# A change to a kernel

A Trainium2 kernel in raw Bass. Each change is traced through the code before it is run; then its result is given, and at the end why.

## The inputs

From the reference program:

~~~python
D_MODEL = 1024
BATCH = 1
SEQ = 128
DEPTH = 2
DEC_BATCH = 1
DEC_SEQ = 256
PAST_LEN = 128
GRID_W = 64
C_CONV = 256
CONV_W = 31
C_FNO = 256
FNO_GROUPS = 4
FNO_GW = C_FNO // FNO_GROUPS
N_HEADS = 8
HEAD_DIM = 64
C_RWKV = N_HEADS * HEAD_DIM
G_RANK = 128
W_RANK = 64
A_RANK = 64
N_DIR = 2
N_BRANCH = 3
D_FF = 2816
N_EXPERTS = 8
TOP_K = 2
D_FF_E = 1408
N_DENSE = (DEPTH + 1) // 2
N_MOE = DEPTH // 2
RMS_EPS = 1e-6
LN_EPS = 1e-5
GN_EPS = 64e-5
OFF_CONV = 0
OFF_FNO = OFF_CONV + 2 * C_CONV
OFF_RWKV = OFF_FNO + C_FNO
N_SHIFT = 3 * C_RWKV + G_RANK + N_DIR * (W_RANK + A_RANK)
OFF_GATE = OFF_RWKV + N_SHIFT
D_IN = OFF_GATE + N_BRANCH * D_MODEL
kernel_name = "hybrid_conv_fnet_rwkv7_diffusion_step"
~~~

The reference program's inputs, by name, type and shape:

~~~text
x_prompt: float32 [1, 128, 1024]
x_sample: float32 [1, 256, 1024]
state_rwkv: float32 [1, 2, 2, 8, 64, 64]
c: float32 [1, 1024]
c_ctx: float32 [1024]
norm1: float32 [2, 1024]
norm2: float32 [2, 1024]
w_ada: float32 [2, 1024, 6144]
b_ada: float32 [2, 6144]
w_in: float32 [2, 1024, 5760]
dw_w: float32 [2, 31, 256]
dw_b: float32 [2, 256]
conv_ln_g: float32 [2, 256]
conv_ln_b: float32 [2, 256]
w_conv_out: float32 [2, 256, 1024]
w_fno_out: float32 [2, 256, 1024]
shift_mu: float32 [2, 1920]
g_up: float32 [2, 128, 512]
dec_w0: float32 [2, 2, 512]
dec_up: float32 [2, 2, 64, 512]
iclr_a0: float32 [2, 2, 512]
iclr_up: float32 [2, 2, 64, 512]
k_k: float32 [2, 512]
k_a: float32 [2, 512]
r_k: float32 [2, 8, 64]
gn_g: float32 [2, 512]
gn_b: float32 [2, 512]
w_rwkv_out: float32 [2, 512, 1024]
w_o: float32 [2, 1024, 1024]
ffn_w_gate: float32 [1, 1024, 2816]
ffn_w_up: float32 [1, 1024, 2816]
ffn_w_down: float32 [1, 2816, 1024]
w_router: float32 [1, 1024, 8]
b_router: float32 [1, 8]
moe_w_gate: float32 [1, 8, 1024, 1408]
moe_w_up: float32 [1, 8, 1024, 1408]
moe_w_down: float32 [1, 8, 1408, 1024]
final_norm: float32 [1024]
~~~

## The kernel

This version passes the check below. Parts that the changes do not touch are left out, as marked.

~~~python
from contextlib import ExitStack
import numpy as np
import concourse.bass as bass
from concourse import mybir
P = 128
DM, DEPTH = 1024, 2
TP, TS = 128, 256
T = TP + TS
SEG = ((0, TP), (TP, T))
KD = DM // P
GRID, CONV_W = 64, 31
CC, CF, CR = 256, 256, 512
# ... lines 13 to 18 left out
LEVELS = 5
NZ = 15
OFF_Z, OFF_G = 768, 2688
DFF, KF = 2816, 22
BRANCHES = (1, 0, 2)
# ... lines 24 to 30 stand in the diff
E_PIECES += [("moe_w_down", k, 1, 0, DM) for k in range(KE - 1)]
E_PIECES += [("moe_w_down", KE - 1, 1, h * DM // 2, DM // 2) for h in range(2)]
NPC = len(E_PIECES)
E_RAW, E_PARTS = NPC // 2, 4
E_AHEAD = E_PARTS - 1
# ... lines 36 to 41 stand in the diff
FILL = 4
F32R = mybir.dt.float32r
I32 = mybir.dt.int32
U32 = mybir.dt.uint32
ALU = mybir.AluOpType
ACT = mybir.ActivationFunctionType
AX = mybir.AxisListType
def tables():
    i = np.arange(P)
    out = {}
    out["ident"] = np.eye(P)
    out["ones"] = np.ones((P, P))
# ... lines 54 to 59 stand in the diff
    c = np.arange(HD)
    ang = 2 * np.pi * (np.outer(c, c) % HD) / HD
    for name, m in (("dft_c", np.cos(ang)), ("dft_s", np.sin(ang))):
        out[name] = np.kron(np.eye(2), m)
    for name, n in (("p", TP), ("s", TS)):
        t = np.arange(n)
        ang = 2 * np.pi * (np.outer(t, t) % n) / n
        scale = 1.0 / np.sqrt(n * HD)
        both = np.stack([np.cos(ang), -np.sin(ang)]) * scale
        out["time_" + name] = both.reshape(2, n // P, P, n).transpose(2, 1, 0, 3).reshape(P, -1)
    s, t = np.arange(C)[:, None], np.arange(C)[None, :]
    both = []
    for strict in (s < t, s > t):
        incl = strict | (s == t)
        both.append(np.concatenate([strict, incl, strict, incl], 1))
    out["pair_mask"] = np.tile(np.concatenate(both, 1), (2, 1))
    lev = []
    for m in range(LEVELS):
        b = 1 << m
        low = (s // (2 * b) == t // (2 * b)) & (s // b > t // b)
        lev += [low, low.T]
    out["level_mask"] = np.tile(np.concatenate(lev, 1), (2, 1))
# ... lines 82 to 88 stand in the diff
        at[k] = (n, v.shape[1])
        n += v.shape[1]
    return at, n
VEC = {
    "A": (("dw_w", 62), ("dw_b", 2), ("conv_ln_g", 2), ("conv_ln_b", 2), ("norm1", 8), ("norm2", 8)),
# ... lines 94 to 97 left out
R_CW, R_RK, R_CNT, R_SL, R_FL, R_PS, R_JL, R_TM = 180, 252, 276, 284, 356, 372, 388, 408
# ... lines 99 to 115 left out
def e_transposes(pe, s, transpose, psum, eprod, i, c):
# ... lines 117 to 120 left out
    for k in range(kn):
        last = transpose(psum[6 + c % 2][:, k * P:(k + 1) * P], eprod[:, (k0 + k) * P:(k0 + k + 1) * P])
# ... lines 123 to 129 left out
def e_rest(eng, s, e_raw, e_w, i, n):
    _, _, kn, _, w = E_PIECES[n % NPC]
    eng.wait_ge(s("e_rounded"), i * NPC + n + 1)
    wr, wl = (p[:, 0:kn * w] for p in e_w[n % E_PARTS])
    eng.tensor_tensor(wl, e_raw[n % E_RAW][:, 0:kn * w], wr.bitcast(F32), ALU.subtract).then_inc(s("e_rest"), 1)
def build(nc, dram, outs, marks):
    yp, ys, new_state = outs
    tcol, ncols = table_columns()
    with ExitStack() as ctx:
# ... lines 139 to 141 left out
        psum = [ctx.enter_context(nc.psum_tensor(f"bank{i}", [P, 512], F32)) for i in range(8)]
        used = {}
        def cut(name, start, n):
            used[name] = (start, start + n)
            assert start + n <= TOTAL, (name, start + n)
            return nc.alloc_sbuf_tensor_at(name, [P, n], F32, offset=base + 4 * start, align_bytes=4)[:, :]
        def parts(name, w, k, *starts):
            return [nc.alloc_sbuf_tensor_at(f"{name}_{part}", [P, k * w], F32R, offset=base + 4 * start, align_bytes=4)[:, :]
                    .rearrange("p (k t) -> p k t", k=k) for part, start in zip(("rounded", "rest"), starts)]
# ... lines 151 to 153 left out
        first = cut("first", o, n_first); o += n_first
# ... lines 155 to 193 left out
        agn1 = cut("agn1", used["BK"][0], NM * T)
# ... lines 195 to 197 left out
        xin = cut("xin", o, 3 * DM).rearrange("p (j d) -> p j d", j=3)
# ... lines 199 to 209 left out
        ada_at = {(l, g): cut(f"ada{l}_{g}", o + 512 * (g - 1) if g else used["adas"][0], 512)
# ... lines 211 to 218 left out
        assert ffn_at + (KF + 6) * T <= used["tok"][0] and used["kk"][1] - used["z"][0] >= KF * T
        ROUTER = TOTAL - 64 - NE
        assert o <= ROUTER, o
        wrt = cut("wrt", ROUTER, 64).rearrange("p (k e) -> p k e", k=KD)
        brt = cut("brt", ROUTER + 64, NE)
        at_ = lambda name: used[name][0]
        merged = [cut(f"merged{k}", at_("Tt") + (4 + k) * T if k < 4 else at_("kk") + (k - 4) * T, T) for k in range(KD)]
        h_parts = {
            "z": parts("h1", T, KD, at_("AR"), at_("BK")),
            "gate": parts("hg", T, KD, at_("AR"), at_("tok")),
            "ffn": parts("h2", T, KD, at_("tok"), at_("vtok")),
            "merged": parts("merged", T, KD, at_("z"), at_("z") + KD * T),
            "prod": parts("prod", T, KF, at_("z"), ffn_at),
        }
        assert at_("z") + 2 * KD * T <= used["cvT"][1]
        NSLOT = 3
        w_parts = [parts(f"weights{i}", P, 4, at_("St") + 1024 * i, at_("St") + 1024 * i + 512) for i in range(NSLOT)]
        branch_parts = [parts("fnp", T, 2, at_("low"), used["cq"][1]), parts("cvp", T, 2, at_("hT"), at_("hT") + 2 * T),
                        parts("yp", T, NM, at_("hT") + 4 * T, at_("Y"))]
        ring_r = [parts(f"ring{i}", 2 * SLOT // 4, 2, at_(f"ring{i}"))[0].rearrange("p a b -> p (a b)") for i in range(RING)]
# ... lines 239 to 253 stand in the diff
        rt_i = rt[:, 560:600].bitcast(I32)
# ... lines 255 to 261 stand in the diff
        BELOW_NORM = min(n for n in range(E_RAW) if used[f"e_raw{n}"][1] > used["sq"][0])
        assert used["e_raw0"][0] >= used["z"][0] + 2 * KD * T
        def tab(name):
            a, n = tcol[name]
            return first[:, a:a + n] if name in FIRST else second[:, a - n_first:a - n_first + n]
        ident, ones, heads, before, iota = (tab(k) for k in ("ident", "ones", "heads", "before", "iota"))
        pair_mask = tab("pair_mask").rearrange("p (d w) -> p d w", d=2)
        level_mask = tab("level_mask").rearrange("p (l w) -> p l w", l=2 * LEVELS)
        time_p = tab("time_p").rearrange("p (j k n) -> p j k n", j=1, k=2)
        time_s = tab("time_s").rearrange("p (j k n) -> p j k n", j=2, k=2)
        eps = {v: tab("eps")[:, i:i + 1] for i, v in enumerate((1e-6, 1e-5, 64e-5))}
# ... lines 273 to 276 left out
                for name, n in VEC[g]:
                    vat[name, l] = (2 * l + gi, r)
                    r += n
        def v(name, l, i=0, n=1):
            g, r = vat[name, l]
# ... lines 282 to 287 stand in the diff
                self.h, self.n = ctx.enter_context(nc.semaphore(name)), 0
        def sem(name):
            if name not in sems:
                sems[name] = Sem(name)
            return sems[name]
        def at(name, *key):
            return sem(name).h, marks.get((name,) + key, 1)
        class Counts:
            def __init__(self, steps):
                self.steps = steps
            def up(self, name, *key, by=1):
                s = sem(name)
                s.n += by
                marks[(name,) + key] = s.n
                if by == 1:
                    self.last = (s.h, s.n)
                return s.h, by
            def step(self):
                return self.up(self.steps)
            def read(self, *job):
                name = f"bank_free{marks.get(('bank',) + job, 0)}"
                self.last = at(name, *job)
                return sem(name).h, 1
# ... lines 311 to 318 left out
        def drained(*job):
            return at(f"bank_free{marks.get(('bank',) + job, 0)}", *job)
# ... lines 321 to 323 left out
        def add(key, src, last):
            blocks.append((key, src, last))
        def halves(key, w, c0, n, last):
            for half in range(2):
                add(key + (half,), cols(w, c0, n, 4 * half), last)
        def add_ada(l, chunks):
            for i in chunks:
                for half in range(2):
                    for j in range(2):
                        add(("ada", l, i, half, j), cols(dram["w_ada"][l], 512 * i + 256 * j, 256, 4 * half), ("ada", l, i, half))
        add_ada(0, range(4))
        for l in range(DEPTH):
# ... lines 336 to 342 left out
            for b in BRANCHES:
                w, k = (("w_conv_out", 2), ("w_fno_out", 2), ("w_rwkv_out", 4))[b]
                for i in range(4):
                    add(("bw", l, b, i, 0), cols(dram[w][l], 256 * i, 256, 0, k), ("br", l, b, 2 * i + 1))
                    halves(("gate", l, b, i), dram["w_in"][l], OFF_G + DM * b + 256 * i, 256, ("gate", l, b, 2 * i + 1))
# ... lines 348 to 395 left out
        def _(sp):
            S = Counts("sync_step")
            for n, (key, (src, k, w), last) in enumerate(blocks):
                if key[0] == "z" and key[2:] == (4, 0):
# ... lines 400 to 402 left out
                    for i, src_ in enumerate((dram["dec_up"][l].rearrange("d r c -> (d r) c"),
                                              dram["iclr_up"][l].rearrange("d r c -> (d r) c"), dram["g_up"][l])):
                        sp.dma_start(low[:, i, :], src_).then_inc(*S.up("low_in", l, by=16))
# ... lines 406 to 414 left out
                sp.dma_start(dst, src).then_inc(*S.up(f"block_in{n % RING}", *key, by=16))
            sp.wait_ge(*at("x_parts", "merged", DEPTH - 1, 3))
            def expert_weights(e, job):
                for n, (name, k0, kn, c0, w) in enumerate(E_PIECES):
                    if job is None and n == BELOW_NORM:
                        sp.wait_ge(*at("h2_ready", DEPTH - 1))
                    if n >= E_RAW and job is None:
                        sp.wait_ge(sem("e_rest").h, n - E_RAW + 1)
                    elif n >= E_RAW:
                        sp.wait_ge(sem("e_rest").h, job * NPC + n - E_RAW + 1)
                    elif job is not None:
                        sp.wait_ge(sem("e_rest").h, (job - 1) * NPC + n - E_RAW + NPC + 1)
                    src = dram[name][0, e].rearrange("(k p) n -> p k n", p=P)[:, k0:k0 + kn, c0:c0 + w]
                    dst = e_raw[n % E_RAW][:, 0:kn * w].rearrange("p (k n) -> p k n", k=kn)
                    sp.dma_start(dst, src).then_inc(sem(e_landed(n)).h, 16)
            expert_weights(0, None)
            sp.wait_ge(*at("jobs_ready"))
# ... lines 432 to 435 left out
            for n in range(E_AHEAD):
                sp.sem_inc(sem(e_landed(n)).h, 16)
            sp.wait_ge(sem("out_stored").h, 16 * 7)
        @block.tensor
        def _(pe):
# ... lines 441 to 456 left out
            def transpose(out, src, n=P):
                return pe.transpose(out, src, ident[0:n, 0:n])
            def mm(out, lhsT, rhs, start, stop):
                return pe.matmul(out, lhsT, rhs, start=start, stop=stop)
# ... lines 461 to 555 left out
            for l in range(DEPTH):
# ... lines 557 to 609 left out
                for m in range(NM):
# ... lines 611 to 614 left out
                    mm(b[:, 0:T], tab("spread")[g, :], ksq[g, 0, :], True, True).then_inc(*E.fill("kkn", l, m))
# ... lines 616 to 863 left out
            s = lambda name: sem(name).h
            pe.sem_inc(s("e_used"), 2)
# ... lines 866 to 870 left out
            def turn_tokens(ks):
                for k in ks:
                    b = begin("htok", k, use=HTOK_BANK[k])
# ... lines 874 to 876 left out
                    last.then_inc(*E.fill("htok", k))
            def h2_pair(g):
                return sem("h2_ready").h, marks.get(("h_even", DEPTH - 1, 1, g), 1)
# ... lines 880 to 886 left out
            for g in range(4):
                pe.wait_ge(*at("h_odd", DEPTH - 1, 1, g))
                pe.wait_ge(*h2_pair(g))
                for k in (2 * g, 2 * g + 1):
                    last = mm(logit[0:NE, 0:T], wrt[:, k, :], hT[:, k, :], k == 0, k == KD - 1)
            last.then_inc(*E.fill("logit"))
            pe.sem_inc(s("e_used"), E_PARTS - 2)
            turn_tokens(range(1))
            b = begin("logit_turned", use=2)
            for j in range(3):
                last = pe.transpose(b[:, j * NE:(j + 1) * NE], lgT[0:NE, j * P:(j + 1) * P], ident[0:NE, 0:NE])
# ... lines 898 to 903 left out
            ch = rt[:, 0:24]
            mm(b[:, 0:24], before, ch, True, False)
            mm(b[:, 8:24], ones, ch[:, 0:16], False, False)
            mm(b[:, 16:24], ones, ch[:, 0:8], False, False)
            for i in range(3):
                last = mm(b[:, 24:32], ones, ch[:, i * NE:(i + 1) * NE], False, i == 2)
# ... lines 910 to 912 left out
            def e_piece(i, n, x, k_out):
                _, k0, kn, _, w = E_PIECES[n]
                pe.wait_ge(s("e_rest"), i * NPC + n + 1)
                wr, wl = e_w[n % E_PARTS]
                for k in range(kn):
                    for c0 in range(0, w, 512):
                        cols_ = slice(k * w + c0, k * w + min(w, c0 + 512))
# ... lines 920 to 924 left out
                last.then_inc(s("e_used"), 1)
            def gather(h, part):
                for j in range(3):
                    last = mm(psum[2 + h][:, :], sel[:, j, :], hT_parts[part][:, j, h * 512:(h + 1) * 512],
# ... lines 929 to 946 stand in the diff
                    pe.wait_ge(s("e_ey"), i * 2 + 2)
                if n_ >= 2:
                    pe.wait_ge(s("e_sc_done"), i * 6 + n_ - 1)
                cols_ = slice(half * 512, (half + 1) * 512)
# ... lines 951 to 954 left out
            pe.wait_ge(s("e_sel"), 1)
            for h in range(2):
                gather(h, 0)
            for k in range(6):
# ... lines 959 to 965 stand in the diff
                pe.wait_ge(s("e_hG"), i * 2 + 2)
                for c in range(3):
                    pe.wait_ge(s("e_prod"), i * 3 + 3 + (1 if c == 2 else 0))
                    if c == 2:
                        slots(i)
                    for n in range(c * CHUNK_PIECES, (c + 1) * CHUNK_PIECES):
                        which = int(E_PIECES[n][0] == "moe_w_up")
# ... lines 973 to 978 stand in the diff
                        e_transposes(pe, s, transpose, psum, eprod, i, c - 1)
                for n in range(3 * CHUNK_PIECES, NPC):
# ... lines 981 to 999 stand in the diff
                    for k in range(4):
                        gate_col = mods[:, DEPTH - 1, 40 + 4 * half + k, t:t + 1].broadcast_to([P, P])
                        last = mm(psum[2 * t + half][:, k * P:(k + 1) * P], gate_col, ident, True, True)
            last.then_inc(*E.up("gate_rows"))
            for n_ in range(6):
                scatter(njobs, n_)
        @block.scalar
        def _(act):
            E = Counts("act_step")
            a = act.activation
            for i, name in enumerate(("c_ctx", "c")):
                act.dma_start(crow[8 * i:8 * i + 8, :], flat(dram[name]).rearrange("(r c) -> r c", c=P))\
                    .then_inc(*E.up("crow_in", by=16))
            act.dma_start(first, dram["tables"][:, 0:n_first]).then_inc(*E.up("first_in", by=16))
            for j in range(3):
                src = dram["x_prompt"][0] if j == 0 else dram["x_sample"][0][(j - 1) * P:j * P, :]
                act.dma_start(xin[:, j, :], src).then_inc(*E.up("x_in", by=16))
            def rows_in(l):
                for g in (2 * l, 2 * l + 1):
                    r = 0
                    for name, n in VEC["AB"[g % 2]]:
                        act.dma_start(rows[r:r + n, g, :], flat(dram[name][l]).rearrange("(r c) -> r c", c=P))\
                            .then_inc(*E.up(f"rows_in{l}", by=16))
                        r += n
            def load_state(l):
                sti = st_in.rearrange("p (h k) -> p h k", h=NH)
                for d in range(2):
                    act.dma_start(sti[64 * d:64 * d + 64, :, :], dram["state_rwkv"][0, l, d].rearrange("h v k -> v h k"))\
                        .then_inc(*E.up("st_in", l, by=16))
            def vectors(l):
                act.wait_ge(*filled("vec", l))
                for g in (2 * l, 2 * l + 1):
                    n = sum(r for _, r in VEC["AB"[g % 2]])
                    ins = a(vec[:, g, 0:n], bank("vec", l)[:, g * P:g * P + n], ACT.Copy)
# ... lines 1034 to 1040 left out
            for k in range(KD):
                act.wait_ge(*filled("xt", k))
                a(xT[:, k, :], bank("xt", k)[:, 0:T], ACT.Copy).then_inc(*E.read("xt", k))
            def ada_copies(l, groups):
                for g in groups:
                    act.wait_ge(*at("block_used", "ada", l, 4 * g + 3, 1))
                    a(ada_at[l, g], psum[4 + g][:, :], ACT.Copy).then_inc(*E.up("ada_copied", l, g))
# ... lines 1048 to 1067 left out
            def convert(n):
# ... lines 1069 to 1076 left out
                a(w_parts[n % NSLOT][0], raw, ACT.Copy).then_inc(*E.up("rounded_ready", *key))
# ... lines 1078 to 1089 left out
            def rounded(phase, l, g, src):
                a(h_parts[phase][0][:, 2 * g:2 * g + 2, :], src, ACT.Copy).then_inc(*E.up("x_rounded", phase, l, g))
            s = lambda name: sem(name).h
            def e_round(i, n0, n1):
                for n in range(n0, n1):
                    _, _, kn, _, w = E_PIECES[n % NPC]
                    act.wait_ge(s("e_used"), i * NPC + n + 1)
                    if n % NPC < E_AHEAD:
                        act.wait_ge(s(e_landed(n % NPC)), i * 16 + 16 * (n // NPC + 1))
                    elif n % E_RAW < E_AHEAD:
                        act.wait_ge(s(e_landed(n)), i * 16 + 16)
                    else:
                        act.wait_ge(s(e_landed(n)), i * (16 * NPC // E_RAW) + 16 * (n // E_RAW + 1))
                    a(e_w[n % E_PARTS][0][:, 0:kn * w], e_raw[n % E_RAW][:, 0:kn * w], ACT.Copy).then_inc(s("e_rounded"), 1)
# ... lines 1104 to 1119 left out
            for l in range(DEPTH):
                squares(l)
                if l == 0:
# ... lines 1123 to 1131 left out
                    act.dma_start(second, dram["tables"][:, n_first:ncols]).then_inc(*E.up("second_in", by=16))
                    act.dma_start(wrt, dram["w_router"][0].rearrange("(k p) e -> p k e", p=P)).then_inc(*E.up("router_in", by=16))
                    act.dma_start(brt, dram["b_router"].broadcast_to([P, NE])).then_inc(*E.up("router_in", by=16))
# ... lines 1135 to 1140 left out
                for m in range(NZ):
                    ahead("z", l, m)
                    act.wait_ge(*filled("z", l, m))
                    a(z[:, m, :], bank("z", l, m)[:, 0:T], ACT.Copy).then_inc(*E.read("z", l, m))
# ... lines 1145 to 1206 left out
                for m in range(2):
                    act.wait_ge(*filled("fno2", l, m))
                    a(fnT[:, m, :], bank("fno2", l, m)[:, 0:T], ACT.Copy).then_inc(*E.read("fno2", l, m))
                exps(0)
                for d in range(2):
                    if d == 1:
                        ada_copies(l, (1, 2))
                    for cp in range(NCP):
                        for i in range(3 if d == 0 else 2):
                            act.wait_ge(*filled("tok", l, d, cp, i))
                            dst = tok[:, i, cp, :] if i < 2 else vtok[:, cp, :]
                            a(dst, bank("tok", l, d, cp, i)[:, :], ACT.Copy).then_inc(*E.read("tok", l, d, cp, i))
# ... lines 1219 to 1224 left out
                    for lev in range(1, LEVELS + 1):
                        for u in range(NCP):
# ... lines 1227 to 1230 left out
                            a(Xs[n % 2], bank("X", l, d, lev, u)[:, :], ACT.Copy).then_inc(*E.read("X", l, d, lev, u))
# ... lines 1232 to 1234 left out
                    for i, step in enumerate(steps(d)):
# ... lines 1236 to 1239 left out
                        a(Wb[i % 2][q, :], bank("W", l, d, i)[q, :], ACT.Copy).then_inc(*E.read("W", l, d, i))
# ... lines 1241 to 1243 left out
                    if d == 0:
                        low_sigmoids(1, 0, range(2, NM))
                        low_sigmoids(1, 1, range(NM))
                        for cp in range(NCP):
# ... lines 1248 to 1250 left out
                            a(Y[:, cp, :], bank("Y", l, d, cp)[:, :], ACT.Copy).then_inc(*E.read("Y", l, d, cp))
# ... lines 1252 to 1256 left out
                    a(so, bank("sf", l, d)[0:64, :], ACT.Copy).then_inc(*E.read("sf", l, d))
                    act.wait_ge(*E.latest())
                    act.dma_start(new_state[0, l, d].rearrange("h v k -> v h k"), so.rearrange("p (h k) -> p h k", h=NH))\
                        .then_inc(*E.up("out_stored", "state", l, d, by=16))
                def branch_rounded(pos, src, g=0):
                    a(branch_parts[pos][0][:, 2 * g:2 * g + 2, :], src, ACT.Copy).then_inc(*E.up("branch_rounded", l, pos, g))
                def branch_convert(pos, m):
# ... lines 1264 to 1268 left out
                    a(high, raw, ACT.Copy).then_inc(*E.up("branch_high", l, pos, m))
# ... lines 1270 to 1276 left out
                for i in range(3 * KD):
# ... lines 1278 to 1317 left out
                    if b_ == 2 and m > 0:
                        act.wait_ge(*at("gated", l, 2, m - 1))
                        a(h_parts["merged"][0][:, m - 1, :], merged[m - 1], ACT.Copy).then_inc(*E.up("m_rounded", l, m - 1))
                act.wait_ge(*at("gated", l, 2, KD - 1))
                a(h_parts["merged"][0][:, KD - 1, :], merged[KD - 1], ACT.Copy).then_inc(*E.up("m_rounded", l, KD - 1))
# ... lines 1323 to 1335 left out
                if l == DEPTH - 1:
                    e_round(0, 0, 1)
                root(l, 1)
                if l == DEPTH - 1:
                    a(stat[:, 95:96], eps[1e-6], ACT.Sigmoid)
                    e_round(0, 1, 2)
                act.wait_ge(*at("modA_ready", l, 1))
                modulate(l, 1)
                if l % 2 == 0:
                    for m in range(KF + 1):
# ... lines 1346 to 1352 left out
                        if m > 0:
                            act.wait_ge(*drained("fu", l, m - 1))
                            a(h_parts["prod"][0][:, m - 1, :], fprod[(m - 1) % 3], ACT.Copy)\
# ... lines 1356 to 1361 left out
            for j in range(2):
                for half in range(2):
                    a(xtok[:, j, half * 512:(half + 1) * 512], bank("xtok", j, half)[:, :], ACT.Copy)\
                        .then_inc(*E.read("xtok", j, half))
            def round_tokens(ks):
                for k in ks:
                    act.wait_ge(*filled("htok", k))
                    flatk = hT_parts[0].rearrange("p j d -> p (j d)")[:, k * 512:(k + 1) * 512]
                    a(flatk, bank("htok", k)[:, :], ACT.Copy).then_inc(*E.up("htok_rounded", k))
            act.wait_ge(*at("out_stored", "state", DEPTH - 1, 1))
            e_round(0, 2, E_AHEAD)
            round_tokens(range(2))
            act.wait_ge(*at("chosen_ready"))
            for i in range(2):
# ... lines 1376 to 1391 stand in the diff
            act.wait_ge(*at("jobs_ready"))
            njobs = act.value_load(rt_i[0:1, 0:1], min_val=NE, max_val=NJOB)
            with act.Fori(0, njobs) as i:
                def e_turn(c):
                    act.wait_ge(s("e_pT_full"), i * 3 + c + 1)
                    src, dst, _ = e_turned(psum, eprodT, c)
                    a(dst, src, ACT.Copy).then_inc(s("e_pT"), 1)
                done = E_AHEAD
                for c, (c0, n) in enumerate(CHUNKS):
                    e_round(i, done, CHUNK_PIECES * (c + 1) + E_PARTS - 1)
                    done = CHUNK_PIECES * (c + 1) + E_PARTS - 1
                    act.wait_ge(s("e_used"), i * NPC + E_PARTS + CHUNK_PIECES * (c + 1))
                    act.wait_ge(s("e_prod"), i * 3 + 3 + c)
                    a(esig[:, 0:n], psum[2 * (c % 2)][:, 0:n], ACT.Sigmoid).then_inc(s("e_sig"), 1)
# ... lines 1406 to 1419 stand in the diff
                for half in range(2):
                    a(ey[0][:, half * 512:(half + 1) * 512], psum[4 + half][:, :], ACT.Copy, scale=wslot).then_inc(s("e_eyr"), 1)
            root_table()
            for j in range(3):
                act.wait_ge(*at("y_sum", j))
                a(htok[:, j, :], yacc[:, j, :], ACT.Square, accum_out=stat[:, 84 + j:85 + j]).then_inc(*E.up("y_squared", j))
                act.wait_ge(*at("y_squared", j))
                a(stat[:, 88 + j:89 + j], stat[:, 84 + j:85 + j], ACT.Sqrt, bias=eps[1e-6], scale=1.0 / DM)\
                    .then_inc(*E.up("y_root", j))
            for j in range(3):
                act.wait_ge(*at("y_ready", j))
                dst = yp[0] if j == 0 else ys[0][(j - 1) * P:j * P, :]
                act.dma_start(dst, yacc[:, j, :]).then_inc(*E.up("out_stored", "y", j, by=16))
        @block.vector
        def _(dve):
            E = Counts("dve_step")
            tt, ts, stt = dve.tensor_tensor, dve.tensor_scalar, dve.scalar_tensor_tensor
            M, A, SUB = ALU.mult, ALU.add, ALU.subtract
# ... lines 1438 to 1446 left out
            def normed(l, which, meanwhile=None):
# ... lines 1448 to 1454 left out
                for g in range(4):
# ... lines 1456 to 1465 left out
                    elif g == 2 and (which == 0 or l % 2 == 0):
                        rest("ffn" if which else "z", l, 1, hT[:, 2:4, :])
            def residual(job, l, gate, which):
                for m in range(KD):
# ... lines 1470 to 1478 left out
                    if job(m)[0] == "fdown":
                        if m < 4:
                            ins.then_inc(sem(f"bank_free{m}").h, 1)
# ... lines 1482 to 1513 left out
            for l in range(DEPTH):
# ... lines 1515 to 1584 left out
                def prep(d):
# ... lines 1586 to 1588 left out
                    for m in range(NM):
                        o_ = slice(m * T, (m + 1) * T)
                        dve.tensor_tensor_scan(tmp4[2][:, o_], tab("reset"), sg[:, o_], 0.0, M, A).then_inc(*E.step())
# ... lines 1592 to 1619 left out
                def later_decay():
                    for m in range(NM):
                        dve.wait_ge(*drained('low', l, 1, 0, m))
                        o_ = slice(m * T, (m + 1) * T)
                        dve.tensor_tensor_scan(cum1[:, o_], tab("reset"), dec1[:, o_], 0.0, M, A).then_inc(*E.step())
# ... lines 1625 to 1839 left out
            def group(a_, n, inner=NE):
                return rt[:, a_:a_ + n * inner].rearrange("p (j e) -> p j e", e=inner)
            lg = rt[:, R_LG:R_LG + 24]
            dve.wait_ge(*filled("logit"))
            dve.tensor_copy(lgT[0:NE, :], bank("logit")[0:NE, 0:T]).then_inc(*E.read("logit"))
            dve.wait_ge(*filled("logit_turned"))
            tt(group(R_LG, 3), bank("logit_turned")[:, 0:24].rearrange("p (j e) -> p j e", e=NE),
               brt.rearrange("p (j e) -> p j e", j=1).broadcast_to([P, 3, NE]), A).then_inc(*E.read("logit_turned"))
            dve.wait_ge(*E.latest())
            for j in range(3):
                dve.max(rt[:, R_MX + 8 * j:R_MX + 8 * j + 8], lg[:, 8 * j:8 * j + 8]).then_inc(*E.step())
            dve.wait_ge(*E.latest())
            mx = group(R_MX, 3)
            tt(rt[:, R_D:R_D + 3], mx[:, :, 0], mx[:, :, 1], SUB).then_inc(*E.step())
            for j in range(3):
                dve.max_index(rt[:, R_IX + 8 * j:R_IX + 8 * j + 8].bitcast(U32), rt[:, R_MX + 8 * j:R_MX + 8 * j + 8],
                                     lg[:, 8 * j:8 * j + 8]).then_inc(*E.step())
            dve.wait_ge(*E.latest())
            dve.tensor_copy(rt[:, R_IF:R_IF + 24], rt[:, R_IX:R_IX + 24].bitcast(U32)).then_inc(*E.step())
            dve.wait_ge(*E.latest())
            code8 = tab("code")[:, 0:NE]
            for i in range(2):
                tt(group(R_OH + 24 * i, 3), code8.rearrange("p (j e) -> p j e", j=1).broadcast_to([P, 3, NE]),
                   group(R_IF, 3)[:, :, i:i + 1].broadcast_to([P, 3, NE]), ALU.is_equal).then_inc(*E.step())
            dve.wait_ge(*E.latest())
            tt(rt[:, 0:24], rt[:, R_OH:R_OH + 24], rt[:, R_OH + 24:R_OH + 48], A).then_inc(*E.up("chosen_ready"))
            def token_rests(ks):
                for k in ks:
                    dve.wait_ge(*at("htok_rounded", k))
                    hi, lo = (p_.rearrange("p j d -> p (j d)")[:, k * 512:(k + 1) * 512] for p_ in hT_parts)
                    tt(lo, bank("htok", k)[:, :], hi.bitcast(F32), SUB).then_inc(*E.read("htok", k))
            token_rests(range(1))
            dve.wait_ge(*filled("rank"))
            rk = rt[:, R_RK:R_RK + 24]
            stt(rk, bank("rank")[:, 0:24], 1.0, rt[:, 0:24], A, M).then_inc(*E.step())
            cnt = rt[:, R_CNT:R_CNT + 8]
            dve.tensor_copy(cnt, bank("rank")[:, 24:32]).then_inc(*E.read("rank"))
            dve.wait_ge(*E.latest())
            by_slot = lambda a_: rt[:, a_:a_ + 72].rearrange("p (j t e) -> p j t e", j=3, t=3)
            for t in range(3):
                ts(by_slot(R_SL)[:, :, t, :], group(R_RK, 3), -1.0 - P * t, None, A).then_inc(*E.step())
            s = lambda name: sem(name).h
            def select_slots(code):
                for j in range(3):
                    ins = ts(sel[:, j, :], iota, rt[:, code(R_SL + 24 * j)], None, ALU.is_equal)
# ... lines 1885 to 1891 stand in the diff
            token_rests(range(1, 6))
            fl = rt[:, R_FL:R_FL + 16]
            for t in range(2):
                ts(fl[:, 8 * t:8 * t + 8], cnt, float(P * (t + 1)), None, ALU.is_gt).then_inc(*E.step())
            dve.wait_ge(*E.latest())
            dve.tensor_tensor_scan(rt[:, R_PS:R_PS + 16], ones[:, 0:16], fl, 0.0, M, A).then_inc(*E.step())
            dve.wait_ge(*E.latest())
            tt(rt[:, R_PS:R_PS + 16], rt[:, R_PS:R_PS + 16], fl, M).then_inc(*E.step())
            jl = rt[:, R_JL:R_JL + 17]
            dve.wait_ge(*E.latest())
            dve.tensor_reduce(jl[:, 0:1], rt[:, R_PS:R_PS + 16], AX.X, ALU.max).then_inc(*E.step())
            dve.wait_ge(*E.latest())
            ts(jl[:, 0:1], jl[:, 0:1], float(NE), None, A).then_inc(*E.step())
            dve.tensor_copy(jl[:, 1:9], code8).then_inc(*E.step())
            extra = group(R_TM, 8, 16)
            tt(extra, rt[:, R_PS:R_PS + 16].rearrange("p (q i) -> p q i", q=1).broadcast_to([P, 8, 16]),
               tab("code")[:, 1:9].rearrange("p (q i) -> p q i", i=1).broadcast_to([P, 8, 16]), ALU.is_equal).then_inc(*E.step())
            dve.wait_ge(*E.latest())
            tt(extra, extra, tab("code")[:, 8:24].rearrange("p (q i) -> p q i", q=1).broadcast_to([P, 8, 16]), M).then_inc(*E.step())
# ... lines 1911 to 1913 left out
            t1 = rt[:, R_TM:R_TM + 17]
            ts(t1, jl, float(NE), -float(NE), ALU.is_ge, M).then_inc(*E.step())
            ts(rt[:, R_TM + 32:R_TM + 49], jl, float(2 * NE), -float(NE), ALU.is_ge, M).then_inc(*E.step())
            dve.wait_ge(*E.latest())
            tt(t1, t1, rt[:, R_TM + 32:R_TM + 49], A).then_inc(*E.step())
# ... lines 1919 to 1921 left out
            dve.tensor_copy(rt_i[:, 1:17], t1[:, 1:17]).then_inc(*E.step())
            dve.tensor_copy(rt_i[:, 0:1], jl[:, 0:1]).then_inc(*E.step())
            dve.tensor_copy(rt_i[:, 17:34], jl).then_inc(*E.up("jobs_ready"))
            dve.wait_ge(*at("zeroed", "yacc"))
            dve.wait_ge(*at("zeroed", "wslot"))
            dve.wait_ge(*at("jobs_ready"))
            dve.sem_inc(s("e_prod"), 3)
            dve.sem_inc(s("e_eyr"), 2)
            njobs = dve.value_load(rt_i[0:1, 0:1], min_val=NE, max_val=NJOB)
# ... lines 1931 to 1940 left out
            def output_rest(i):
                for half in range(2):
                    dve.wait_ge(s("e_eyr"), i * 2 + half + 1)
                    cols_ = slice(half * 512, (half + 1) * 512)
                    stt(ey[1][:, cols_], psum[4 + half][:, :], wslot, ey[0][:, cols_].bitcast(F32), M, SUB).then_inc(s("e_ey"), 1)
            def e_rests(i, n0, n1):
                for n in range(n0, n1):
                    e_rest(dve, s, e_raw, e_w, i, n)
            for i in range(2):
                dve.wait_ge(*at("weights_ready", i))
            for i in range(2):
                oh = group(R_OH + 24 * i, 3)
                tt(oh, oh, group(R_P + 3 * i, 3, 1).broadcast_to([P, 3, NE]), M).then_inc(*E.step())
            dve.wait_ge(*E.latest())
            first_, second_ = (rt[:, R_OH + 24 * i:R_OH + 24 * i + 24].rearrange("p (j t e) -> p j t e", j=3, t=1)
# ... lines 1956 to 1965 stand in the diff
                    src, rounded_, dst = e_turned(psum, eprodT, c)
                    tt(dst, src, rounded_.bitcast(F32), SUB).then_inc(s("e_pT_rest"), 1)
                done = E_AHEAD
                output_rest(i)
                for c, (c0, n) in enumerate(CHUNKS):
                    for n_ in range(3 * c, 3 * c + 3 if c < 2 else 6):
# ... lines 1972 to 1977 stand in the diff
                    tt(esig[:, 0:n], esig[:, 0:n], psum[2 * (c % 2)][:, 0:n], M).then_inc(s("e_silu"), 1)
                    dve.wait_ge(s("e_silu"), i * 3 + c + 1)
# ... lines 1980 to 1990 stand in the diff
                hG_rest(i + 1)
                e_rests(i, GATHERED_AT + E_PARTS, NPC + E_AHEAD)
            output_rest(njobs)
            dve.wait_ge(*at("gate_rows"))
            dve.wait_ge(*at("fin_row_in"))
            dve.wait_ge(*drained("xtok", 2, 1))
            def scaled(j):
                for half in range(2):
                    add_output(njobs, 2 * j + half)
                for half in range(2):
                    y = yacc[:, j, half * 512:(half + 1) * 512]
                    dve.wait_ge(s("e_sc_done"), njobs * 6 + 2 * j + half + 1)
# ... lines 2003 to 2017 left out
        def _(pool):
            E = Counts("pool_step")
            def rests(*kinds, first=0, count=None):
                for n in phase_pieces(*kinds)[first:count]:
# ... lines 2022 to 2025 left out
            def add_square(l, which, k, m):
# ... lines 2027 to 2030 left out
                pool.tensor_tensor(sq[:, k, :], sq[:, k, :], sq[:, m, :], ALU.add).then_inc(*E.up("sq_added", l, which, k))
# ... lines 2032 to 2038 left out
            for l in range(DEPTH):
# ... lines 2040 to 2044 left out
                rests(("z", l), ("cf", l), first=NSLOT)
                pool.wait_ge(*filled("cf", l, 5))
                pool.memset(St, 0.0).then_inc(*E.up("St_zero", l))
                for d in range(2):
                    pool.wait_ge(*filled("pair", l, d, NCP - 1, NH // 2 - 1))
                    for u in range(NCP):
                        pool.tensor_copy(Tt[:, u, :, :], tab("eye64").rearrange("p (a w) -> p a w", a=1).broadcast_to([P, NH, C]))\
# ... lines 2052 to 2058 left out
                for i in range(3 * KD):
                    rests(("gate", l), first=max(2 * i + 2, NSLOT), count=2 * i + 4)
# ... lines 2061 to 2065 left out
                rests(("o", l), first=10, count=13)
                add_square(l, 1, 2, 3)
                rests(("o", l), first=13)
# ... lines 2069 to 2071 left out
                if l % 2 == 0:
                    rests(("fg", l), ("fu", l), ("fd", l), count=NSLOT)
                    x_rests("ffn", l)
                    rests(("fg", l), ("fu", l), ("fd", l), first=NSLOT)
            pool.wait_ge(*filled("o", DEPTH - 1, KD - 1))
            for zero in (ey[0], ey[1], selT):
                pool.memset(zero.bitcast(F32), 0.0).then_inc(*E.step())
            pool.memset(wslot, 0.0).then_inc(*E.up("zeroed", "wslot"))
            e_rest(pool, lambda name: sem(name).h, e_raw, e_w, 0, 0)
# ... lines 2081 to 2086 stand in the diff
        "ffn_w_gate", "ffn_w_up", "ffn_w_down", "w_router", "b_router",
        "moe_w_gate", "moe_w_up", "moe_w_down", "final_norm"]
_OUTS = [(1, TP, DM), (1, TS, DM), (1, DEPTH, 2, NH, HD, HD)]
def kernel(**inputs):
    import concourse.bacc as bacc
    from concourse.bass_utils import run_bass_kernel_spmd as run
    arrays = {n: np.ascontiguousarray(inputs[n]) for n in _INS}
    arrays["tables"] = np.concatenate(list(tables().values()), 1)
    marks = {}
    for _ in range(2):
        nc = bacc.Bacc("TRN2", target_bir_lowering=False, num_devices=1)
        dram = {n: nc.dram_tensor(f"in_{n}", a.shape, F32, kind="ExternalInput").ap() for n, a in arrays.items()}
        outs = [nc.dram_tensor(f"out_{i}", s, F32, kind="ExternalOutput").ap() for i, s in enumerate(_OUTS)]
# ... lines 2100 to 2102 left out
~~~

## The check

Each version is built for the chip and then run in the instruction-level simulator with its race detector on. The run must end, and the outputs must be finite and agree with the reference within bounds. A version can fail by a data race, a semaphore race, a deadlock, NaN or inf, wrong values, a read of memory that it has not written, or a refusal by the build. The simulator fills memory that was never written with NaN and refuses most reads of bytes that still belong to an earlier tile.

## Change 1, to the kernel above

~~~diff
--- before.py
+++ after.py
@@ -24,7 +24,7 @@
 NE, DE, KE = 8, 1408, 11
 CHUNKS = ((0, 512), (512, 512), (1024, 384))
 DOWN = ((0, 4), (4, 4), (8, 3))
-GATHER_AT, GATHERED_AT = 29, 31
+SELECT_AT, SLOTS_AT, ROWS_AT, GATHERED_AT = 20, 20, 27, 31
 HTOK_BANK = (0, 1, 4, 5, 6, 7)
 SCATTER_AT = (3, 5, 7, 9, 11, 13)
 E_PIECES = [(which, 2 * k, 2, c0, n) for c0, n in CHUNKS for which in ("moe_w_gate", "moe_w_up") for k in range(KD // 2)]
@@ -36,6 +36,7 @@
 assert NPC % E_RAW == 0 and NPC % E_PARTS == 0
 CHUNK_PIECES = KD
 NCODE = 3 * NE
+E_RAW_AT = 25640
 NJOB = 16
 DECAY = float(np.exp(-0.5))
 F32 = mybir.dt.float32
@@ -54,6 +55,7 @@
     out["before"] = (i[:, None] < i[None, :]) * 1.0
     out["iota"] = np.tile(np.arange(P), (P, 1))
     out["code"] = np.tile(np.arange(24), (P, 1))
+    out["token"] = i[:, None] + P * np.arange(4)[None, :]
     out["eps"] = np.tile(np.array([1e-6, 1e-5, 64e-5, 0.0]), (P, 1))
     out["heads"] = (i[:, None] // HD == i[None, :] // HD) * 1.0
     out["spread"] = (i[:, None] % 32 == 16 * (i[None, :] // HD)) * 1.0
@@ -82,7 +84,7 @@
     out["eye64"] = np.tile(np.eye(C), (2, 1))
     out["reset"] = np.tile(np.arange(T) % C != 0, (P, 1))
     return {k: np.asarray(v, np.float32) for k, v in out.items()}
-FIRST = ("ident", "ones", "before", "iota", "code", "eps")
+FIRST = ("ident", "ones", "before", "iota", "code", "token", "eps")
 def table_columns():
     at, n = {}, 0
     for k, v in tables().items():
@@ -239,15 +241,19 @@
         wide = [parts(f"wide{i}", P, 4, at_("hT") + 512 * i)[0] for i in range(3)]
         o = low_end
         htok = cut("htok", o, 3 * DM).rearrange("p (j d) -> p j d", j=3)
-        hT_parts = parts("htoken", DM, 3, o, o + 3 * DM); o += 6 * DM
+        hT_parts = parts("htoken", DM, 3, o, o + 3 * DM)
+        h_sums = cut("h_sums", o, 3 * DM).rearrange("p (j d) -> p j d", j=3)
+        hgt = cut("hgt", o + 3 * DM, DM); o += 6 * DM
         hG = parts("hG", P, KD, o, o + DM); o += 2 * DM
         eprod = cut("eprod", o, DE); o += DE
-        hgt = cut("hgt", used["eprod"][0], DM)
+        hgt0 = cut("hgt0", used["eprod"][0], DM)
         ey = [p_[:, 0, :] for p_ in parts("ey", DM, 1, o, o + DM)]; o += 2 * DM
         eprodT = parts("eprodT", P, KE, o, o + DE); o += 2 * DE
         sel, selT = parts("sel", P, 3, o, o + 3 * P); o += 6 * P
-        wsel = cut("wsel", o, 3); o += 3
+        wsel = cut("wsel", o, 6).rearrange("p (j w) -> p j w", w=2); o += 6
         wslot = cut("wslot", o, 1); o += 1
+        wnext = cut("wnext", o, 1); o += 1
+        rows_at = cut("rows_at", o, 1).bitcast(I32); o += 1
         esig = cut("esig", o, 512); o += 512
         lgT = cut("lgT", used["esig"][0], T)
         rt = cut("rt", o, 900); o += 900
@@ -255,7 +261,8 @@
         yacc = cut("yacc", used["hT"][0], 3 * DM).rearrange("p (j d) -> p j d", j=3)
         xtok = cut("xtok", used["xT"][0], 3 * DM).rearrange("p (j d) -> p j d", j=3)
         fin_row = cut("fin_row", o, DM); o += DM
-        o = (o + 7) // 8 * 8
+        assert o <= E_RAW_AT
+        o = E_RAW_AT
         e_raw = [cut(f"e_raw{i}", o + i * DM, DM) for i in range(E_RAW)]; o += E_RAW * DM
         e_w = [[p[:, 0, :] for p in parts(f"e_w{i}", DM, 1, o + 2 * i * DM, o + (2 * i + 1) * DM)] for i in range(E_PARTS)]
         assert o + 2 * E_PARTS * DM <= ROUTER
@@ -282,6 +289,7 @@
             return vec[:, g, r + i:r + i + n]
         def gsig(i):
             return tmp4[3 if i % 8 >= 4 else 0][:, (i % 4) * T:(i % 4 + 1) * T]
+        h_rows = nc.dram_tensor("h_rows", [T, DM], F32, kind="Internal").ap()
         sems = {}
         class Sem:
             def __init__(self, name):
@@ -929,18 +937,22 @@
                               part + j == 0, part == 1 and j == 2)
                 if part == 1:
                     last.then_inc(s("e_gather"), 1)
-            def turn_gathered(i):
+            def turn_gathered(first):
                 for h in range(2):
-                    pe.wait_ge(s("e_hgt"), i * 2 + h + 1)
+                    if first:
+                        pe.wait_ge(s("e_hgt"), h + 1)
                     for k in range(4):
-                        last = transpose(psum[h][:, k * P:(k + 1) * P], hgt[:, (4 * h + k) * P:(4 * h + k + 1) * P])
+                        last = transpose(psum[h][:, k * P:(k + 1) * P], (hgt0 if first else hgt)[:, (4 * h + k) * P:(4 * h + k + 1) * P])
                     last.then_inc(s("e_hT_full"), 1)
             def slots(i):
                 for j in range(3):
-                    transpose(psum[4][:, j * P:(j + 1) * P], sel[:, j, :].bitcast(F32))
+                    last = transpose(psum[4][:, j * P:(j + 1) * P], sel[:, j, :].bitcast(F32))
+                last.then_inc(s("e_selT_full"), 1)
+            def slot_rows(i):
+                pe.wait_ge(s("e_wsel"), i + 1)
                 for j in range(3):
-                    last = mm(psum[5][:, 0:1], sel[:, j, :].bitcast(F32), wsel[:, j:j + 1], j == 0, j == 2)
-                last.then_inc(s("e_selT_full"), 1)
+                    last = mm(psum[5][:, 0:2], sel[:, j, :].bitcast(F32), wsel[:, j, :], j == 0, j == 2)
+                last.then_inc(s("e_slot_full"), 1)
             def scatter(i, n_):
                 j, half = divmod(n_, 2)
                 if n_ == 0:
@@ -959,7 +971,8 @@
                 pe.wait_ge(*drained("htok", k))
             for h in range(2):
                 gather(h, 1)
-            turn_gathered(0)
+            turn_gathered(True)
+            slot_rows(0)
             pe.wait_ge(*at("jobs_ready"))
             njobs = pe.value_load(rt_i[0:1, 0:1], min_val=NE, max_val=NJOB)
             with pe.Fori(0, njobs) as i:
@@ -973,6 +986,8 @@
                         e_piece(i, n, hG, lambda k, c0: (psum[2 * (c % 2) + which], k == 0, k == KD - 1))
                         if n in SCATTER_AT:
                             scatter(i, SCATTER_AT.index(n))
+                        if n == SLOTS_AT:
+                            slot_rows(i + 1)
                     if c == 1:
                         pe.wait_ge(s("e_sc_done"), i * 6 + 6)
                     if c > 0:
@@ -981,19 +996,16 @@
                     k0 = E_PIECES[n][1]
                     if k0 == 0:
                         pe.wait_ge(s("e_selT"), i * 2 + 2)
+                        pe.wait_ge(s("e_rows_at"), i + 2)
                     if k0 == DOWN[1][0]:
                         e_transposes(pe, s, transpose, psum, eprod, i, 2)
                     for c in range(3):
                         if k0 == DOWN[c][0]:
                             pe.wait_ge(s("e_pT_rest"), i * 3 + c + 1)
                     e_piece(i, n, eprodT, lambda k, c0: (psum[4 + (E_PIECES[n][3] + c0) // 512], k == 0, k == KE - 1))
-                    if n == GATHER_AT:
-                        pe.wait_ge(s("e_sel"), i + 2)
-                        for h in range(2):
-                            for part in range(2):
-                                gather(h, part)
-                    elif n == GATHERED_AT:
-                        turn_gathered(i + 1)
+                    if n == GATHERED_AT:
+                        pe.wait_ge(s("e_rows_in"), i * 16 + 16)
+                        turn_gathered(False)
             pe.wait_ge(s("e_hG"), njobs * 2 + 2)
             for t in range(2):
                 for half in range(2):
@@ -1376,16 +1388,16 @@
                 a(rt[:, R_P + 3 * i:R_P + 3 * i + 3], rt[:, R_D:R_D + 3], ACT.Sigmoid, scale=1.0 if i == 0 else -1.0)\
                     .then_inc(*E.up("weights_ready", i))
             round_tokens(range(2, 6))
-            def e_gathered(i):
+            def e_gathered():
                 for h in range(2):
-                    act.wait_ge(s("e_gather"), i * 2 + h + 1)
-                    a(hgt[:, h * 512:(h + 1) * 512], psum[2 + h][:, :], ACT.Copy).then_inc(s("e_hgt"), 1)
+                    act.wait_ge(s("e_gather"), h + 1)
+                    a(hgt0[:, h * 512:(h + 1) * 512], psum[2 + h][:, :], ACT.Copy).then_inc(s("e_hgt"), 1)
             def e_hG_round(i):
                 for h in range(2):
                     act.wait_ge(s("e_hT_full"), i * 2 + h + 1)
                     a(hG[0][:, 4 * h:4 * h + 4, :], psum[h][:, :].rearrange("p (k s) -> p k s", k=4), ACT.Copy)\
                         .then_inc(s("e_hG_rounded"), 1)
-            e_gathered(0)
+            e_gathered()
             act.dma_start(fin_row, dram["final_norm"].rearrange("(o d) -> o d", o=1).broadcast_to([P, DM]))\
                 .then_inc(*E.up("fin_row_in", by=16))
             e_hG_round(0)
@@ -1406,14 +1418,13 @@
                     if c == 1:
                         act.wait_ge(s("e_selT_full"), i + 1)
                         a(selT, psum[4][:, 0:3 * P].rearrange("p (j s) -> p j s", j=3), ACT.Copy).then_inc(s("e_selT"), 1)
-                        a(wslot, psum[5][:, 0:1], ACT.Copy).then_inc(s("e_selT"), 1)
+                        act.wait_ge(s("e_rows_at"), i + 1)
+                        a(wslot, wnext, ACT.Copy).then_inc(s("e_selT"), 1)
                     if c > 0:
                         e_turn(c - 1)
                 e_round(i, done, done + 4)
                 e_turn(2)
-                e_round(i, done + 4, GATHER_AT + E_PARTS)
-                e_gathered(i + 1)
-                e_round(i, GATHER_AT + E_PARTS, GATHERED_AT + E_PARTS)
+                e_round(i, done + 4, GATHERED_AT + E_PARTS)
                 e_hG_round(i + 1)
                 e_round(i, GATHERED_AT + E_PARTS, NPC + E_AHEAD)
                 act.wait_ge(s("e_used"), i * NPC + E_PARTS + NPC)
@@ -1885,7 +1896,7 @@
                 return ins
             def select_weights(code):
                 for j in range(3):
-                    ins = dve.tensor_copy(wsel[:, j:j + 1], rt[:, code(R_CW + 24 * j)])
+                    ins = dve.tensor_copy(wsel[:, j, 0:1], rt[:, code(R_CW + 24 * j)])
                 return ins
             dve.wait_ge(*E.latest())
             select_slots(lambda at_: slice(at_, at_ + 1)).then_inc(s("e_sel"), 1)
@@ -1956,10 +1967,16 @@
                                .broadcast_to([P, 3, 3, NE]) for i in range(2))
             tt(by_slot(R_CW), first_, second_, A).then_inc(*E.step())
             dve.wait_ge(*E.latest())
-            select_weights(lambda at_: slice(at_, at_ + 1))
+            dve.tensor_copy(wsel[:, :, 1], tab("token")[:, 0:3]).then_inc(*E.step())
+            select_weights(lambda at_: slice(at_, at_ + 1)).then_inc(s("e_wsel"), 1)
             hG_rest(0)
             dve.wait_ge(s("e_rest"), 1)
             e_rests(0, 1, E_AHEAD)
+            def slot_values(i):
+                dve.wait_ge(s("e_slot_full"), i + 1)
+                dve.tensor_copy(rows_at, psum[5][:, 1:2])
+                dve.tensor_copy(wnext, psum[5][:, 0:1]).then_inc(s("e_rows_at"), 1)
+            slot_values(0)
             with dve.Fori(0, njobs) as i:
                 def e_turn_rest(c):
                     dve.wait_ge(s("e_pT"), i * 3 + c + 1)
@@ -1972,6 +1989,13 @@
                         e_rests(i, done, SCATTER_AT[n_] + E_AHEAD)
                         done = SCATTER_AT[n_] + E_AHEAD
                         add_output(i, n_)
+                    if c == 2:
+                        e_rests(i, done, SELECT_AT)
+                        dve.wait_ge(s("e_selT_full"), i + 1)
+                        code = dve.value_load(rt_i[0:1, bass.ds(i + 19, 1)], min_val=0, max_val=NCODE - 1)
+                        select_slots(lambda at_: bass.ds(code + at_, 1))
+                        select_weights(lambda at_: bass.ds(code + at_, 1)).then_inc(s("e_wsel"), 1)
+                        done = SELECT_AT
                     e_rests(i, done, CHUNK_PIECES * (c + 1) + E_PARTS - 1)
                     done = CHUNK_PIECES * (c + 1) + E_PARTS - 1
                     dve.wait_ge(s("e_sig"), i * 3 + c + 1)
@@ -1980,11 +2004,8 @@
                     tt(eprod[:, c0:c0 + n], esig[:, 0:n], psum[2 * (c % 2) + 1][:, 0:n], M).then_inc(s("e_prod"), 1)
                     if c > 0:
                         e_turn_rest(c - 1)
-                    if c == 2:
-                        dve.wait_ge(s("e_selT_full"), i + 1)
-                        code = dve.value_load(rt_i[0:1, bass.ds(i + 19, 1)], min_val=0, max_val=NCODE - 1)
-                        select_slots(lambda at_: bass.ds(code + at_, 1))
-                        select_weights(lambda at_: bass.ds(code + at_, 1)).then_inc(s("e_sel"), 1)
+                dve.wait_ge(s("e_selT"), i * 2 + 2)
+                slot_values(i + 1)
                 e_rests(i, done, done + 4)
                 e_turn_rest(2)
                 e_rests(i, done + 4, GATHERED_AT + E_PARTS)
@@ -2081,6 +2102,24 @@
             for k in range(6):
                 pool.wait_ge(*filled("htok", k))
             pool.memset(yacc, 0.0).then_inc(*E.up("zeroed", "yacc"))
+            for k in range(6):
+                pool.wait_ge(*drained("htok", k))
+            s = lambda name: sem(name).h
+            pool.wait_ge(s("e_gather"), 2)
+            for j in range(3):
+                pool.tensor_tensor(h_sums[:, j, :], hT_parts[0][:, j, :].bitcast(F32), hT_parts[1][:, j, :].bitcast(F32), ALU.add)\
+                    .then_inc(*E.up("row_summed"))
+                pool.wait_ge(*at("row_summed"))
+                pool.dma_start(h_rows[j * P:(j + 1) * P, :], h_sums[:, j, :]).then_inc(*E.up("rows_stored", by=16))
+            pool.wait_ge(*at("rows_stored"))
+            pool.wait_ge(*at("jobs_ready"))
+            njobs = pool.value_load(rt_i[0:1, 0:1], min_val=NE, max_val=NJOB)
+            with pool.Fori(0, njobs) as i:
+                pool.wait_ge(s("e_rows_at"), i + 2)
+                pool.wait_ge(s("e_hT_full"), i * 2 + 2)
+                pool.sem_inc(s("e_rows_go"), 1)
+                pool.indirect_dma_start(hgt, None, h_rows, bass.IndirectOffsetOnAxis(rows_at, 0))\
+                    .then_inc(s("e_rows_in"), 16)
 _INS = ["x_prompt", "x_sample", "state_rwkv", "c", "c_ctx", "norm1", "norm2", "w_ada", "b_ada", "w_in",
         "dw_w", "dw_b", "conv_ln_g", "conv_ln_b", "w_conv_out", "w_fno_out", "shift_mu", "g_up",
         "dec_w0", "dec_up", "iclr_a0", "iclr_up", "k_k", "k_a", "r_k", "gn_g", "gn_b", "w_rwkv_out", "w_o",
~~~

### Trace

1. The hunks in order:
   - Constants: GATHER_AT goes, SELECT_AT, SLOTS_AT (20) and ROWS_AT (27) arrive, and E_RAW_AT = 25640.
   - Tables: a four-column "token", listed in FIRST.
   - SBUF: h_sums over hT_parts[0], hgt over the start of hT_parts[1], hgt0 over eprod, wsel with 6 columns, and new wnext and rows_at; e_raw starts at a fixed place.
   - DRAM: internal h_rows [384, 1024].
   - PE: turn_gathered(first), slots (bank 4), slot_rows (bank 5, `e_wsel`, `e_slot_full`); the loop's gather is removed and waits on `e_rows_at` and `e_rows_in` are added.
   - ACT: one e_gathered, and wslot copied from wnext.
   - DVE: selection moved before piece 20's rest; slot_values writes rows_at and wnext.
   - Pool: sums rows, stores them, then an indirect DMA per job into hgt.

2. Tables. The code order is ident, ones, before, iota, code, token, eps, so FIRST stays a prefix and `second[:, a - n_first:...]` still fits. Token is [P,4] with value p + 128j; `tab("token")[:, 0:3]` is in bounds and loaded by the `first` DMA.

3. Space. The new words are wsel +3, wnext 1, rows_at 1 and tables +4. From low_end to the end of fin_row is 6144+2048+1408+2048+2816+768+6+1+1+1+512+900+1024 = 17677 words. `assert o <= E_RAW_AT` needs low_end <= 7963. The line that sets low_end is left out, as is TOTAL. The upper end is 25640 + 18·1024 + 8·1024 = 52264 words, below 208 KiB (53248 words) by 984 words, less base and the router's 72. Growth is small, so neither total can be shown to fail.

4. Does h_sums destroy data still wanted? Its bytes are hT_parts[0]; output j equals input 0's addresses, element for element. Pool first waits all six `drained("htok", k)`, so ACT's high part and DVE's low part are written, and then `e_gather` >= 2. The gather order is part 0 for both halves, then part 1, with an increment at the end of each part 1 half. The Trainium skill says matmuls complete in program order, so 2 means every gather read is over. The in-loop gather is gone, and no later read of hT_parts is printed.

5. Pool to DMA: each sum increments `row_summed`, and `at("row_summed")` is evaluated right after `up`, giving 1, 2, 3. That wait also covers the warning about Pool cores and DMA visibility. Three stores share `rows_stored`; the only wait is after all three, at 48, the full total, so no partial count can satisfy it. Only then does the loop read h_rows. hgt covers hT_parts[1][:, 0, :], whose last reader is sum j = 0, already waited for.

6. Are the row numbers right? PE computes sel[:, j]ᵀ · wsel[:, j, :] over j. Column 1 gives 128j + p for the one token in a slot, and h_rows is stored as `[j * P:(j + 1) * P]` from token-major h_sums. Values to 383 are exact after conversion to int32. An empty slot gives row 0, not a zero row: a difference from the old gather. Its weight, column 0, is 0, and ACT's `scale=wslot` and DVE's `stt(..., wslot, ...)` make its output 0, and selT has no entry for it. The row is finite, so this closes.

7. First use. wsel column 1 is written, then column 0 by select_weights, whose last copy raises `e_wsel` to 1. DVE's queue is strict FIFO; rows and columns written by its earlier instructions precede that completion. PE: turn_gathered(True) waits `e_hgt` 1 and 2, reads hgt0, raises `e_hT_full` to 2; slot_rows(0) waits `e_wsel` 1, writes bank 5 columns 0 and 1. Bank 5 held htok tokens, drained before the second gather part. DVE's slot_values(0) waits `e_slot_full` 1, so the two engines are not in bank 5 together. Then output_rest(0) reads bank 5 whole: written finite data times a wslot of 0.

8. Can DVE's rewrite of sel overtake a reader? Job i, DVE: c = 0 ends with done = 11, c = 1 with 19; at c = 2, `e_rests(i, 19, 20)`, then wait `e_selT_full` >= i+1. PE raises that in slots(i), at the head of c = 2, after pieces 0 to 15 and after slot_rows(i) of the previous job. So all readers of sel and wsel are complete. slots(i) needs `e_prod` >= 3i+4, DVE's chunk 0 product, already made. No cycle.

9. Is there a deadlock at piece 20? PE's piece 20 needs `e_rest` 21 of the job, which DVE makes after selection; selection waits only for slots(i). PE then waits `e_wsel` >= i+2: first loop value 2, met by the second selection. In job 5 it is 7. At piece 24 PE waits `e_rows_at` >= i+2. DVE gets there after chunk 2's product and e_turn_rest(1). Those need pieces up to 23 and e_transposes of chunk 1, both issued by PE before piece 24, and ACT's turn. ACT's rounding to 27 needs `e_used` 27 with four initial credits, that is piece 22 used. Closed.

10. Bank 5 in a middle job. slot_rows(i+1) writes at n = 20. The earlier readers are ACT's ey copy and output_rest(i), both behind `e_eyr` and then DVE's `e_wsel`. DVE's read comes after `e_slot_full` i+2, and down pieces overwrite bank 5 only after `e_rows_at` i+2. Bank 4 is guarded by `e_selT` 2i+2. The scatter's bank is in an omitted line, but scatters end at n = 13 and `e_sc_done` 6i+6 is waited at c = 1.

11. wnext and wslot. ACT's wslot copy in job i waits `e_rows_at` >= i+1: 1 from slot_values(0) for i = 0. DVE waits `e_selT` >= 2i+2, whose second increment is that copy, before writing the next wnext. output_rest(i) read the old wslot before chunk 0's product, and slots(i) follows that. The same value then scales job i's output. The first copy in slot_values has no increment, yet FIFO completion places it before the second, which carries `e_rows_at`.

12. Indirect DMA. Job 0: `e_rows_at` 2 and `e_hT_full` 2, both met. Job i: `e_hT_full` 2i+2 means the previous hgt was transposed. PE waits `e_rows_in` 16i+16, with one DMA in flight, so only a full 16 passes. Could rows_at be overwritten while the DMA reads it? The next slot_values needs slot_rows of job i+1, behind PE's `e_rows_in` wait. Closed. SBUF offsets [P,1] int32, a DRAM source and the GpSimd queue agree with the skill's rule that indirect DMA belongs to GPSIMD. `e_rows_go` is only incremented; no printed wait uses it.

13. Removed waits. Banks 2 and 3 no longer receive a gather in the loop, so `e_gather`/`e_hgt` loop waits are unnecessary. c = 1 of the next job waits `e_prod` 3i+3 before reusing them. Transposes at 31 write banks 0 and 1 after chunk 2's product, already waited through e_transposes. ACT's `e_round` bounds now run 27, 31, 35, 39, matching NPC = 36 and E_AHEAD = 3. At last job 15, `rt_i[34]` is the same index that the old selection loaded. The final ACT write to htok over h_sums follows the stores through `rows_stored`, `e_rows_in` and PE.

14. No certain fault is met. The riskiest new access is the reuse of rows_at and hgt by an asynchronous gather, closed by `pe.wait_ge(s("e_rows_in"), i * 16 + 16)` and `pool.wait_ge(s("e_hT_full"), i * 2 + 2)`. What remains is the unseen space total, the semaphore count with seven new names, and the builder's treatment of the indirect DMA. The forecast is a pass.

Verdict before the run: it passes the check (chance of passing: 79 in 100).

### Result

The version passed the check. It also gave the right result on a Trainium2 chip.

## Why change 1 passed

A near version failed with a data race:

~~~text
RaceCondition: Single-core race (core 0)
WRITE(htok_164) without proper synchronization with prior op READ(htoken_rounded_165) which is PE instruction #9465, but this WRITE is only synchronized with PE instructions through #9460.
Prior Instruction I-12062 :  PE Matmult wait:S[e_sel]>=1 out=[dt.float32@bank2_set:[[512, 128], [1, 512]]] in=[dt.float32r@htoken_rounded_165_set:[[3072, 128], [1, 512]], dt.float32r@sel_rounded_175_set:[[384, 128], [1, 128]]] start_tensor_calc=True stop_tensor_calc=False tile_size=(128, 128) tile_position=(0, 0) 
[cut]
~~~

From that version to this one (the hunks that bear on the fault; 3 others are left out):

~~~diff
--- before.py
+++ after.py
@@ -243,7 +243,9 @@
         htok = cut("htok", o, 3 * DM).rearrange("p (j d) -> p j d", j=3)
         hT_parts = parts("htoken", DM, 3, o, o + 3 * DM)
-        hgt = cut("hgt", o, DM); o += 6 * DM
+        h_sums = cut("h_sums", o, 3 * DM).rearrange("p (j d) -> p j d", j=3)
+        hgt = cut("hgt", o + 3 * DM, DM); o += 6 * DM
         hG = parts("hG", P, KD, o, o + DM); o += 2 * DM
         eprod = cut("eprod", o, DE); o += DE
+        hgt0 = cut("hgt0", used["eprod"][0], DM)
         ey = [p_[:, 0, :] for p_ in parts("ey", DM, 1, o, o + DM)]; o += 2 * DM
         eprodT = parts("eprodT", P, KE, o, o + DE); o += 2 * DE
@@ -1391,5 +1392,5 @@
                 for h in range(2):
                     act.wait_ge(s("e_gather"), h + 1)
-                    a(hgt[:, h * 512:(h + 1) * 512], psum[2 + h][:, :], ACT.Copy).then_inc(s("e_hgt"), 1)
+                    a(hgt0[:, h * 512:(h + 1) * 512], psum[2 + h][:, :], ACT.Copy).then_inc(s("e_hgt"), 1)
             def e_hG_round(i):
                 for h in range(2):
@@ -2104,12 +2105,12 @@
             for k in range(6):
                 pool.wait_ge(*drained("htok", k))
+            s = lambda name: sem(name).h
+            pool.wait_ge(s("e_gather"), 2)
             for j in range(3):
-                pool.tensor_tensor(htok[:, j, :], hT_parts[0][:, j, :].bitcast(F32), hT_parts[1][:, j, :].bitcast(F32), ALU.add)\
+                pool.tensor_tensor(h_sums[:, j, :], hT_parts[0][:, j, :].bitcast(F32), hT_parts[1][:, j, :].bitcast(F32), ALU.add)\
                     .then_inc(*E.up("row_summed"))
                 pool.wait_ge(*at("row_summed"))
-                pool.dma_start(h_rows[j * P:(j + 1) * P, :], htok[:, j, :]).then_inc(*E.up("rows_stored", by=16))
-            s = lambda name: sem(name).h
+                pool.dma_start(h_rows[j * P:(j + 1) * P, :], h_sums[:, j, :]).then_inc(*E.up("rows_stored", by=16))
             pool.wait_ge(*at("rows_stored"))
-            pool.wait_ge(s("e_gather"), 2)
             pool.wait_ge(*at("jobs_ready"))
             njobs = pool.value_load(rt_i[0:1, 0:1], min_val=NE, max_val=NJOB)
~~~

The easiest break is Pool's first sum. `htok` and `hT_parts[0]` both start at `o = low_end`, so the sum overwrites the rounded tokens that PE's first gather reads. `drained("htok", k)` shows only that ACT and DVE have filled both parts; it says nothing of PE's gather.

The line that holds is `pool.wait_ge(s("e_gather"), 2)`, now ahead of the sums. PE raises that semaphore on the last matmul of each half's part 1. Both part 0 gathers are issued earlier, and the Trainium skill states that matmuls complete in program order.

The near version had the same wait, but after the sum loop. Its message reports a WRITE of `htok_164` against PE's READ of `htoken_rounded_165` by I-12062, a matmul into bank 2 with wait `S[e_sel]>=1`: the start of gather half 0, part 0. The writer's instruction is cut. The printed code writes `htok` in two places: Pool's `tensor_tensor(htok[:, j, :], ...)`, which the near version adds, and ACT's `Square` after the job loop, which the passing kernel before the change also has. So the writer is Pool's sum. The rule, overwrite only after the last read is ordered, comes from the message. Renaming to `h_sums` moves no byte; the earlier wait is what cures this pair.

The near version also put ACT's gathered copy `hgt` at `o`, over row block 0 of the sums, with nothing printed ordering it against Pool. The message does not report that pair; `hgt0` over `eprod` removes it.

The trace in hindsight. The forecast was right. Step 4 decided it: it placed `h_sums` on `hT_parts[0]` and closed the overwrite with `e_gather` at 2. Step 14 ranked the reuse of `rows_at` and `hgt` riskier, while the near version broke at the place step 4 had closed. Steps 7 and 11 take completion order from DVE's strict FIFO; step 3 lacked `low_end`, `TOTAL` and `base`; step 13 leaned on a wait in the left-out part of `e_transposes`. The result settles the space total, the semaphore count with seven new names, and the builder's acceptance of the indirect DMA. Index 34, loaded only if there are 16 jobs, lies past `rt_i[:, 17:34]`; the result does not settle that.

To carry over. When a new step writes into a buffer that aliases another engine's operand, check that a wait on that reader's completion stands before the first write, since a wait for the operand's producers, or one placed after the writes, does not order it.
